# A change to a kernel

A Trainium2 kernel in raw Bass. Each change is traced through the code before it is run; then its result is given, and at the end why.

## The inputs

From the reference program:

~~~python
D_MODEL = 1024
BATCH = 1
SEQ = 1024
DEPTH = 1
N_MEM = 256
EPS = 1e-5
NEG_INF = -1e30
H_A = 8
HD_A = 64
D_A = H_A * HD_A
WIN_DIL = ((128, 1), (512, 4), (2048, 16))
BLK = 128
D_B = D_MODEL - D_A
S5_CH = 16
S5_G = D_B // S5_CH
S5_P = 64
D_IN = 3 * D_A + D_B
NUM_BUCKETS = 32
REL_MAX_DIST = 2048
H_X = 4
HD_X = 128
D_X = H_X * HD_X
N_EXPERTS = 32
TOP_K = 4
D_FF = D_MODEL
SWIGLU_ALPHA = 1.702
SWIGLU_LIMIT = 7.0
MOE_BLOCK = 128
kernel_name = "hybrid_dilated_s5_moe_trunk"
_drawn_inputs = setup_inputs
def setup_inputs(seed: int = 0) -> dict:
    key = jax.random.key(seed)
    ks = iter(jax.random.split(key, 40))
    def nrm(shape, scale):
        return scale * jax.random.normal(next(ks), shape, jnp.float32)
    def gain(shape):
        return 1.0 + nrm(shape, 0.01)
    L = DEPTH
    n_idx = jnp.arange(S5_P, dtype=jnp.float32)
    return {
        "x": nrm((BATCH, SEQ, D_MODEL), 1.0),
        "mem": nrm((BATCH, N_MEM, D_MODEL), 1.0),
        "rel_bias": nrm((NUM_BUCKETS, H_A), 0.2),
        "norm_mix": gain((L, D_MODEL)),
        "w_in": nrm((L, D_MODEL, D_IN), D_MODEL ** -0.5),
        "s5_a_re": -0.5 + nrm((L, S5_G, S5_P), 0.01),
        "s5_a_im": math.pi * n_idx + nrm((L, S5_G, S5_P), 0.01),
        "s5_b_re": nrm((L, S5_G, S5_P, S5_CH), (2 * S5_CH) ** -0.5),
        "s5_b_im": nrm((L, S5_G, S5_P, S5_CH), (2 * S5_CH) ** -0.5),
        "s5_c_re": nrm((L, S5_G, S5_CH, S5_P), (2 * S5_P) ** -0.5),
        "s5_c_im": nrm((L, S5_G, S5_CH, S5_P), (2 * S5_P) ** -0.5),
        "s5_log_dt": jax.random.uniform(next(ks), (L, S5_G), jnp.float32,
                                        math.log(1e-3), math.log(1e-1)),
        "s5_d": nrm((L, D_B), 1.0),
        "w_glu": nrm((L, D_B, D_B), D_B ** -0.5),
        "b_glu": nrm((L, D_B), 0.01),
        "g_out_attn": gain((L, D_A)),
        "g_out_ssm": gain((L, D_B)),
        "w_out": nrm((L, D_MODEL, D_MODEL), D_MODEL ** -0.5),
        "norm_xattn": gain((L, D_MODEL)),
        "norm_mem": gain((L, D_MODEL)),
        "w_xq": nrm((L, D_MODEL, D_X), D_MODEL ** -0.5),
        "w_xkv": nrm((L, D_MODEL, 2 * D_X), D_MODEL ** -0.5),
        "w_xo": nrm((L, D_X, D_MODEL), D_X ** -0.5),
        "norm_moe": gain((L, D_MODEL)),
        "w_router": nrm((L, D_MODEL, N_EXPERTS), D_MODEL ** -0.5),
        "b_router": nrm((L, N_EXPERTS), 0.01),
        "w1": nrm((L, N_EXPERTS, D_MODEL, 2 * D_FF), D_MODEL ** -0.5),
        "b1": nrm((L, N_EXPERTS, 2 * D_FF), 0.01),
        "w2": nrm((L, N_EXPERTS, D_FF, D_MODEL), D_FF ** -0.5),
        "b2": nrm((L, N_EXPERTS, D_MODEL), 0.01),
        "norm_final": gain((D_MODEL,)),
    }
def setup_inputs(seed=0):
    import zlib
    import numpy as np
    out = dict(_drawn_inputs(seed))
    spreads = {}
    factors = {'s5_a_re': 64.0,
     'b_glu': 5.786,
     'g_out_attn': 3.736,
     'g_out_ssm': 3.739,
     'norm_xattn': 8.0,
     'norm_mem': 8.0,
     'b1': 64.0,
     'b2': 64.0,
     'norm_final': 30.762,
     'norm_moe': 8.0,
     'b_router': 8.0}
    for name, (base, spread) in spreads.items():
        noise = np.random.default_rng([zlib.crc32(name.encode()), seed]).standard_normal(out[name].shape)
        drawn = base * np.exp(spread * noise) if base else spread * noise
        out[name] = __import__('jax').numpy.asarray(drawn.astype(out[name].dtype))
    for name, factor in factors.items():
        out[name] = (out[name] * factor).astype(out[name].dtype)
    return out
~~~

## The kernel

This version passes the check below. Parts that the changes do not touch are left out, as marked.

~~~python
import math
from collections import namedtuple
from contextlib import ExitStack
import numpy as np
import concourse.bass as bass
from concourse import mybir
F32 = mybir.dt.float32
I32 = mybir.dt.int32
U32 = mybir.dt.uint32
ACT = mybir.ActivationFunctionType
ALU = mybir.AluOpType
AX = mybir.AxisListType
P = 128
E = 32
D = 1024
S = 1024
NB = S // P
KC = D // P
# ... lines 19 to 28 left out
ST = 64
# ... lines 30 to 32 left out
TOPK, F = 4, 1024
LIMIT, ALPHA = 7.0, 1.702
LINE, FAR_LINE, BIAS = 1280, 896, 448
# ... lines 36 to 38 left out
SLOTS = ((16,), (0,), (30, 31)) + tuple((r,) for i in range(1, 14) for r in (i, 30 - i)) + ((15,), (14,))
SLOT_WIDTH = tuple(RANK_WIDTH[r[0]] if len(r) == 1 else P for r in SLOTS)
NS = len(SLOTS)
# ... lines 42 to 48 left out
ONEHOT_ROWS = NUM_BUCKETS + 1
# ... lines 50 to 67 left out
        self.eng, self.sem, self.n = eng, sem, 0
    def step(self, ins):
        self.n += 1
        ins.then_inc(self.sem, 1)
        return self.n
    def link(self, ins):
        self.eng.wait_ge(self.sem, self.step(ins))
def memory(nc, ctx):
    m = {}
    def at(name, kib, shape, dt=F32):
        t = nc.alloc_sbuf_tensor_at(name, shape, dt, offset=BASE + int(kib * KB))
        m[name] = t
        return t
# ... lines 81 to 185 left out
    at("idxf", 154.75, [P, NB, 8])
    at("gates", 155, [P, NB, TOPK])
    at("gsum", 155.25, [P, 2, NB])
# ... lines 189 to 194 stand in the diff
    at("at_row", 48.125, [P, NB])
# ... lines 196 to 248 left out
    m["ps"] = ctx.enter_context(nc.psum_tensor("ps", [P, 8, 512], F32))
# ... lines 250 to 253 left out
def root(nc, m, ch, col, width, n=1):
    cols = slice(col, col + n)
# ... lines 256 to 261 left out
        sem(n) for n in ("mem_in", "par_in", "c_in", "b_in", "gain_in", "mix_in", "bn_in", "oh_in"))
    wa_in = [sem(f"wa_in{i}") for i in range(6)]
    line_out, skewed, u_out, U_in, zero_ok, pad_out, k_out, m1_in = (
        sem(n) for n in ("line_out", "skewed", "u_out", "U_in", "zero_ok", "pad_out", "k_out", "m1_in"))
# ... lines 266 to 270 left out
        sem(n) for n in ("lam_ok", "lam_act", "lam_inv", "s5_step", "prep_ok", "tables_ok", "bt_ok", "cp_step"))
    scan_step, ones_row = sem("scan_step"), sem("ones_row")
    scored, maxed, exped, den_step, divided, probs_t, near_ok, far_t, far_ok, valued, squares, normed = (
        sem(n) for n in ("scored", "maxed", "exped", "den_step", "divided", "probs_t", "near_ok", "far_t", "far_ok", "valued", "squares", "normed"))
# ... lines 275 to 279 left out
    banks, at = [], {}
    def plan(name, who):
        at[name] = len(banks)
# ... lines 283 to 418 left out
        def x_out(half, k):
            g = at[("x", half, k)]
            act.wait_ge(t_full, g + 1)
            nc.scalar.activation(m.xnT[:, k, half * 512:(half + 1) * 512], t_bank(g), ACT.Identity, scale=m.g_mix[:, k:k + 1]).then_inc(t_act, 1)
# ... lines 423 to 519 left out
        def x_out(half, k):
            g = at[("x", half, k)]
            dve.wait_ge(t_full, g + 1)
            nc.vector.tensor_scalar(m.xnT[:, k, half * 512:(half + 1) * 512], t_bank(g), m.g_mix[:, k:k + 1], None, ALU.mult).then_inc(t_dve, 1)
# ... lines 524 to 629 left out
        ch = Chain(dve, den_step)
# ... lines 631 to 693 left out
        def transposes(sources, width=P):
            def emit(out):
                for i, src in enumerate(sources):
                    rows = src.shape[0]
                    last = nc.tensor.transpose(out[:, i * width:i * width + rows], src, m.ident[0:rows, 0:rows])
                return last
# ... lines 700 to 766 left out
        def four(operand, width=P):
            def emit(out):
                for n in range(4):
                    lhs, rhs = operand(n)
                    last = nc.tensor.matmul(out[0:width, n * P:(n + 1) * P], lhs, rhs, start=True, stop=True)
                return last
# ... lines 773 to 880 left out
        ch = Chain(pool, s5_step)
# ... lines 882 to 1004 left out
def moe_row(nc, m, b, quarters=range(4)):
    for q in quarters:
        out = m.xn[:, b % 4, WIN * q:WIN * q + WIN].rearrange("p (k r) -> p k r", r=32)
        last = nc.vector.scalar_tensor_tensor(out=out, in0=part(m.h[:, b], q), scalar=m.rs[:, b:b + 1], in1=part(m.g_row[:], q), op0=ALU.mult, op1=ALU.mult)
    return last
def mixer(nc, m, a, sem):
# ... lines 1011 to 1014 left out
        sem(n) for n in ("gelued", "sq_b", "sq_h", "rooted_d", "step_pool", "step_dve", "step_act"))
    summed = sem("summed")
    gated, scaled_b, h_ready, xn_ready, maxed_x, exped_x, px_ready, y_added = (
        sem(n) for n in ("gated", "scaled_b", "h_ready", "xn_ready", "maxed_x", "exped_x", "px_ready", "y_added"))
    groups, at = [], {}
    def plan(name, count, by):
        at[name] = len(groups)
# ... lines 1022 to 1048 left out
    def bank(i):
        return m.ps[:, i % 8, :]
    def copied(eng, i):
        eng.wait_ge(d_dve if groups[i] == "dve" else d_act, groups[:i + 1].count(groups[i]))
# ... lines 1053 to 1070 left out
    def on_sync(sp):
        for n in range(2):
            sp.dma_start(m.wo_a[:, n], chunked(a.w_out[0:D_A], slice(512 * n, 512 * n + 512))).then_inc(wout_in[n], 16)
        for g in range(4):
            sp.dma_start(m.h[32 * g:32 * g + 32], a.x.rearrange("(b i g) d -> g i b d", g=4, i=32)[g]).then_inc(h_in, 16)
        sp.dma_start(m.wglu[:], a.w_glu.rearrange("(k p) n -> p k n", p=P)).then_inc(wglu_in, 16)
        sp.wait_ge(gelued, 8)
        for t in range(T):
            sp.dma_start(a.y_dram[:, :, t, :].rearrange("g c j -> c g j"), m.U[t * CH:(t + 1) * CH]).then_inc(yg_out, 16)
        sp.wait_ge(yg_out, 16 * T)
        sp.dma_start(m.yT[:], a.y_dram.rearrange("(m g) c t j -> (g c) m t j", m=MB)).then_inc(y_in, 16)
        for n in range(2):
            sp.dma_start(m.wo_b[:, n], chunked(a.w_out[D_A:D], slice(512 * n, 512 * n + 512))).then_inc(wout2_in, 16)
        sp.wait_ge(filled, at["PB"])
        sp.dma_start(m.wxq[:], chunked(a.w_xq, slice(0, 512))).then_inc(wxq_in, 16)
        sp.wait_ge(gated, 8)
        sp.dma_start(m.wxo[:], a.w_xo.rearrange("(k p) n -> p k n", p=P)).then_inc(wxo_in, 16)
# ... lines 1088 to 1096 left out
            def emit(out):
                for k in range(kc):
                    last = nc.tensor.matmul(out[:, 0:width], weights(k), moving(k), start=(k == 0), stop=(k == kc - 1))
                return last
            group(emit)
        def transposes(sources):
            def emit(out):
                for n, src in enumerate(sources):
                    last = nc.tensor.transpose(out[:, n * P:(n + 1) * P], src, m.ident[:])
                return last
            group(emit)
        def emit_y(q):
            def emit(out):
                for n in range(4):
                    last = nc.tensor.matmul(out[:, n * P:(n + 1) * P], m.Cp[:, 4 * q + n, CH:CH + P], m.V[:, 0:J, 0, 4 * q + n],
                                            start=True, stop=True)
                return last
# ... lines 1114 to 1158 left out
                def emit(out):
                    for n in range(2):
                        q = 4 * half + 2 * pair + n
                        last = nc.tensor.matmul(out[:, n * N_MEM:(n + 1) * N_MEM], m.qxT[:, hd, q * P:(q + 1) * P], m.kmT[:, hd, :],
                                                start=True, stop=True)
                    return last
# ... lines 1165 to 1180 left out
        ch = Chain(dve, step_dve)
# ... lines 1182 to 1264 left out
        ch = Chain(act, step_act)
# ... lines 1266 to 1309 left out
    def on_gpsimd(pool):
        ch = Chain(pool, step_pool)
# ... lines 1312 to 1331 left out
def router(nc, m, a, sem, mixed):
# ... lines 1333 to 1335 left out
    wr_in, quarters_ok, g_row_in, blank_ok, table_in, table_out, list_in = (
        sem(n) for n in ("wr_in", "quarters_ok", "g_row_in", "blank_ok", "table_in", "table_out", "list_in"))
    filled, r_act, r_dve = sem("r_filled"), sem("r_act"), sem("r_dve")
    step_dve, step_pool = sem("step_dve_r"), sem("step_pool_r")
# ... lines 1340 to 1345 stand in the diff
        if b:
            groups += [("RT", b - 1, 0), ("RT", b - 1, 1)]
        if b >= 2:
            groups.append(("RK", b - 2))
# ... lines 1350 to 1358 stand in the diff
        eng.wait_ge(filled, at[name] + 1)
    def copied(eng, i):
        eng.wait_ge(r_act if by_act[i] else r_dve, by_act[:i + 1].count(by_act[i]))
    def router_weights(act):
        act.dma_start(m.wr[:], a.w_router.rearrange("(k p) e -> p k e", p=P)).then_inc(wr_in, 16)
        act.dma_start(m.br[:], a.b_router.rearrange("(a n) -> a n", a=1).to_broadcast([P, E])).then_inc(wr_in, 16)
    def sums_stored(eng):
        for n in range(4):
            eng.wait_ge(acc_out[n], 48 if n < WIN // P else 32)
    def rows_stored(eng):
        for done in xn_out:
            eng.wait_ge(done, 32)
# ... lines 1371 to 1377 stand in the diff
        sp.dma_start(m.g_row[:], a.norm_moe.rearrange("(a n) -> a n", a=1).to_broadcast([P, D])).then_inc(g_row_in, 16)
# ... lines 1379 to 1385 left out
        sp.wait_ge(sorted_ok, 1)
# ... lines 1387 to 1399 stand in the diff
            copied(act, at[("XO", b, 1)])
# ... lines 1401 to 1425 left out
        exps(NB - 1)
# ... lines 1427 to 1432 stand in the diff
            if i >= 8:
                copied(pe, i - 8)
            emit(bank(*name)).then_inc(filled, 1)
        def output(b, n):
            def emit(out):
                for k in range(H_X):
                    last = nc.tensor.matmul(out, m.oT[:, k, b * P:(b + 1) * P], m.wxo[:, k, n * 512:(n + 1) * 512], start=(k == 0), stop=(k == H_X - 1))
                return last
            fill(("XO", b, n), emit)
        def transposes(b):
            copied(pe, at[("XO", b, 0)])
            copied(pe, at[("XO", b, 1)])
            for half in range(2):
                def emit(out):
                    for i in range(4):
                        k = 4 * half + i
                        last = nc.tensor.transpose(out[:, i * P:(i + 1) * P], m.h[:, b, k * P:(k + 1) * P], m.ident[:])
                    return last
                fill(("RT", b, half), emit)
        def logits(b):
            copied(pe, at[("RT", b, 0)])
            copied(pe, at[("RT", b, 1)])
            def emit(out):
                for k in range(KC):
                    last = nc.tensor.matmul(out[:, 0:E], m.hB[:, b % 4, k, :], m.wr[:, k, :], start=(k == 0), stop=(k == KC - 1))
                return last
            fill(("LG", b), emit)
        def ranks(b):
            pe.wait_ge(masked, b + 1)
            pe.wait_ge(counted, b + 1)
            def emit(out):
                nc.tensor.matmul(out[:, 0:E], m.tri[:], m.maskE[:, b, :], start=True, stop=False)
                return nc.tensor.matmul(out[:, 0:E], m.ones[:], m.cum[:, b, :], start=False, stop=True)
            fill(("RK", b), emit)
# ... lines 1467 to 1480 left out
                logits(b - 1)
# ... lines 1482 to 1497 stand in the diff
        def read(ins):
            ins.then_inc(r_dve, 1)
        def add(b, n):
            ready(dve, "XO", b, n)
# ... lines 1502 to 1505 left out
            read(v.tensor_copy(m.hB[:, b % 4, 4:8, :].rearrange("p k t -> p (k t)"), bank("RT", b, 1)))
# ... lines 1507 to 1510 left out
            read(v.scalar_tensor_tensor(out=logit, in0=bank("LG", b)[:, 0:E], scalar=m.rs[:, b:b + 1], in1=m.br[:], op0=ALU.mult, op1=ALU.add))
# ... lines 1512 to 1524 left out
        def place(b):
            ready(dve, "RK", b)
            read(v.tensor_tensor(m.m4[:, b], m.m4[:, b], bank("RK", b)[:, 0:E].unsqueeze(1).to_broadcast([P, TOPK, E]), ALU.mult))
            copied(dve, at[("RK", b)])
            ch.link(v.reduce_sum(m.rank[:, b, :], m.m4[:, b], AX.X))
            rank, low, high, first = (m.ranki[:, i, b, :] for i in range(4))
            ch.link(v.tensor_copy(rank, m.rank[:, b, :]))
            ch.step(v.tensor_scalar(low, rank, P - 1, 8, ALU.bitwise_and, ALU.logical_shift_left))
            ch.link(v.tensor_scalar(high, rank, 7, None, ALU.logical_shift_right))
            ch.link(v.tensor_tensor(low, low, high, ALU.bitwise_or))
            v.tensor_tensor(m.place[:, b, :], low, first, ALU.bitwise_or).then_inc(placed, 1)
            dve.wait_ge(exped, b + 1)
            ch.link(v.reciprocal(m.gsum[:, 1, b:b + 1], m.gsum[:, 0, b:b + 1]))
            v.tensor_scalar(m.rec[:, b, :, 1], m.gates[:, b, :], m.gsum[:, 1, b:b + 1], None, ALU.mult).then_inc(placed, 1)
        def rows(b, quarters=range(4)):
# ... lines 1540 to 1566 left out
        place(NB - 2)
# ... lines 1568 to 1574 stand in the diff
        copied(dve, at[("TOT",)])
        for r in range(4):
            top = m.ranked[:, 8 * r:8 * r + 8]
            ch.link(v.max(top, key[r % 2]))
            if r < 3:
# ... lines 1580 to 1587 stand in the diff
        for slot, width in enumerate(SLOT_WIDTH):
# ... lines 1589 to 1606 stand in the diff
        g.memset(m.xg0[:], 0.0)
        ch = Chain(pool, step_pool)
        ch.link(g.memset(m.blank[:], 0))
        g.iota(m.blank[:, :, 0].rearrange("p (n w) -> p n w", w=2), [[0, E * NB // 2], [P, 2]], base=DUMP, channel_multiplier=1).then_inc(blank_ok, 1)
# ... lines 1611 to 1615 left out
        g.affine_select(out=m.tri[:], in_=m.tri[:], compare_op=ALU.is_gt, fill=0.0, base=0, pattern=[[1, P]],
                        channel_multiplier=-1).then_inc(consts, 1)
        g.iota(m.iota_e[:], [[1, E]], base=0, channel_multiplier=0, allow_small_or_imprecise_dtypes=True).then_inc(consts, 1)
        ready(pool, "XO", 0, 0)
        g.iota(m.qcol_i[:], [[0, 1]], base=0, channel_multiplier=1).then_inc(consts, 1)
        g.iota(m.rev[:], [[-1, E]], base=E - 1, channel_multiplier=0, allow_small_or_imprecise_dtypes=True).then_inc(consts, 1)
        g.iota(m.at_row[:], [[P, NB]], base=0, channel_multiplier=1, allow_small_or_imprecise_dtypes=True).then_inc(consts, 1)
# ... lines 1623 to 1628 stand in the diff
        last.then_inc(consts, 1)
        def scatter(b):
            pool.wait_ge(placed, 2 * b + 2)
            for k in range(TOPK):
# ... lines 1633 to 1636 left out
        for b in range(NB):
# ... lines 1638 to 1640 left out
            root(nc, m, ch, b, D).then_inc(rooted, 1)
# ... lines 1642 to 1650 stand in the diff
    return "columns" if i < 8 or s != NS - 1 else "rows"
def piece_source(a, form, i, e):
    if form == "columns":
# ... lines 1654 to 1669 left out
    return tile[:] if form == "columns" else tile[:].rearrange("p k n -> p (k n)").rearrange("p (k n) -> p k n", n=512)
# ... lines 1671 to 1674 left out
def load_rows(sp, m, a, s, e, sem, row=0, first=True):
    if first:
        for r in range(4):
# ... lines 1678 to 1684 stand in the diff
    rest = [w - P for w in SLOT_WIDTH]
    tiles_of = [2 if x else 1 for x in wide]
    tile0 = [sum(tiles_of[:s]) for s in range(NS + 1)]
    JF = F // P
    row_in = [sem("row_in0"), sem("row_in1")]
    gathered, scattered = [sem("gathered0"), sem("gathered1")], [sem("scattered0"), sem("scattered1")]
    high_in, low_ok, pair_in, pair_out = sem("high_in"), sem("low_ok"), sem("pair_in"), sem("pair_out")
    block_in, block_sq, block_root, block_ok, block_out, gfin_in = (
        sem(n) for n in ("block_in", "block_sq", "block_root", "block_ok", "block_out", "gfin_in"))
    tail_in, tail_idx, tail_sum, tail_sq, tail_root, tail_ok, tail_out, root_step, spilled = (
        sem(n) for n in ("tail_in", "tail_idx", "tail_sum", "tail_sq", "tail_root", "tail_ok", "tail_out", "root_step", "spilled"))
# ... lines 1696 to 1699 left out
    l2_full, l2_dve, o_ready, idx_ok, col_ok, init_f, need_ok = (
        sem(n) for n in ("l2_full", "l2_dve", "o_ready", "idx_ok", "col_ok", "init_f", "need_ok"))
    turned = sem("turned")
    more = {n: sem("more_" + n) for n in ("idx", "in", "xt", "xc", "w", "row", "l1", "glu", "sig", "act", "at", "ac", "l2", "o", "out", "free", "seen")}
    groups, at = [], {}
    def plan(name, who):
        at[name] = len(groups)
# ... lines 1707 to 1711 left out
    blocks_of = [4 if half == 0 else -(-rest[s] // 32) for s in range(NS) for half in range(tiles_of[s])]
# ... lines 1713 to 1737 left out
    def sent(eng, q):
        if q >= 0:
            eng.wait_ge(scattered[q % 2], 16 * sum(sent_of[p] for p in range(q + 1) if p % 2 == q % 2))
# ... lines 1741 to 1747 stand in the diff
        i = (n - PIECE0[s]) // len(SLOTS[s])
# ... lines 1749 to 1754 left out
    def on_sync(sp):
        regs = [sp.alloc_register(f"expert_sp{i}") for i in range(4)]
        sp.wait_ge(init_f, 8)
        for s in range(NS):
            experts = []
# ... lines 1760 to 1763 left out
            if not turned_out[s]:
# ... lines 1765 to 1767 left out
                for i, e in enumerate(experts):
                    load_rows(sp, m, a, s, e, row_in[s % 2], 2 * i, paired[s])
            if s == 0:
                sp.dma_start(m.gfin[:], a.norm_final.rearrange("(a n) -> a n", a=1).to_broadcast([P, D])).then_inc(gfin_in, 16)
                sp.dma_start(m.high[ST:P], m.gate_l[0:ST]).then_inc(high_in, 16)
                for r in range(4):
                    sp.dma_start(m.sel[32 * r:32 * r + 1, 0:ST], m.ones[0:1, 0:ST]).then_inc(high_in, 16)
                    sp.dma_start(m.sel[32 * r + 2:32 * r + 3, ST:P], m.ones[0:1, ST:P]).then_inc(high_in, 16)
                for r in (2, 3):
                    sp.dma_start(m.sel[32 * r + 1:32 * r + 2, :], m.ones[0:1, :]).then_inc(high_in, 16)
# ... lines 1778 to 1800 left out
        with sp.If(sp.snap(flag, min_val=0, max_val=1) > 0):
# ... lines 1802 to 1826 left out
    def on_gpsimd(pool):
        g = nc.gpsimd
        last_row, last_token, last_quarter = pool.to_reg(S + WIN - 1), pool.to_reg(S - 1), pool.to_reg(4 * S - 1)
        last_part = pool.to_reg(4 * (S + WIN) - 1)
# ... lines 1831 to 1837 stand in the diff
                pool.reg_load(reg, m.slot_e[0:1, rank:rank + 1])
                experts.append(pool.snap(reg, min_val=0, max_val=E - 1))
            e = experts[0]
# ... lines 1841 to 1847 left out
            if paired[s]:
                pool.wait_ge(high_in, 16 * 11)
                for i, x in enumerate(experts):
                    g.tensor_copy(m.gx[:, c, 0, 2 * i:2 * i + 2], m.idx_q[:].rearrange("p e w b -> p (e w b)")[:, bass.ds(x * NB, 2)]).then_inc(idx_ok if i else low_ok, 1)
                    g.tensor_copy(m.sx[:, c, i:i + 1], m.idx_s[:, bass.ds(x * NB, 1)]).then_inc(idx_ok if i else low_ok, 1)
                g.tensor_tensor(m.low[:, 1:2], m.gate_l[:, bass.ds(e * NB, 1)], m.low[:, 0:1], ALU.mult).then_inc(low_ok, 1)
                pool.wait_ge(low_ok, 3 * paired[:s + 1].count(True))
# ... lines 1855 to 1862 stand in the diff
                g.tensor_copy(m.gs[:, c, :], m.gate_l[:, bass.ds(e * NB, 2)]).then_inc(idx_ok, 1)
            elif wide[s]:
# ... lines 1865 to 1873 stand in the diff
                if q >= 2:
                    pool.wait_ge(turned, q - 1)
                pool.wait_ge(idx_ok, 3 * s + 1)
                for b in range(blocks_of[q]):
                    pool.indirect_dma_start(xg[q % 2][:, b, :], None, xn_quarters, bass.IndirectOffsetOnAxis(m.gx[:, s % 3, half, b:b + 1], 0),
                                            bounds_check=last_quarter, oob_is_err=False).then_inc(gathered[q % 2], 16)
        def scatter(s):
            for half in range(tiles_of[s]):
# ... lines 1882 to 1893 left out
                if paired[s]:
# ... lines 1895 to 1897 left out
                    pool.indirect_dma_start(a.acc_dram, bass.IndirectOffsetOnAxis(m.sx[0:ST, s % 3, 1:2], 0), orow[q % 2][ST:P, :], None,
                                            bounds_check=last_row, oob_is_err=True, compute_op=ALU.add).then_inc(scattered[q % 2], 16)
# ... lines 1900 to 1910 stand in the diff
                gather(s + 1)
# ... lines 1912 to 1920 left out
        ch = Chain(pool, root_step)
# ... lines 1922 to 1935 left out
        with pool.If(pool.snap(flag, min_val=0, max_val=1) > 0):
# ... lines 1937 to 1965 left out
    def on_tensor(pe):
        group = [0]
        def put(emit):
            n = group[0]
            if n >= 2:
                t_copied(pe, n - 2)
# ... lines 1972 to 1977 stand in the diff
            pe.wait_ge(m.w_in[n % RING], 16 * (n // RING + 1))
        def rows_by_weights(s, i, bank, moved, half):
            shared = len(SLOTS[s])
# ... lines 1981 to 1984 left out
            for k in range(4):
                for x, view in enumerate(views):
                    cols = slice(ST * x, ST * x + ST) if shared == 2 else slice(0, P)
# ... lines 1988 to 2034 left out
        def act_in(s, c):
            pe.wait_ge(acted, acts_before[s] + c + 1)
            def emit(out):
                for i in range(4):
                    last = nc.tensor.transpose(out[:, P * i:P * i + P], m.act[:, c, i * P:(i + 1) * P], m.ident[:])
                return last
            put(emit)
        def broad(s):
            W = SLOT_WIDTH[s]
            x_ready(s)
            for j in range(JF):
                bank = m.ps[:, j % 4, :]
# ... lines 2047 to 2050 left out
                for part in range(2):
# ... lines 2052 to 2054 left out
                    view = piece_view(m, "columns", s, i)
                    for k in range(KC):
# ... lines 2057 to 2062 stand in the diff
            def second(j, ks):
                i = 8 + j // 2
# ... lines 2065 to 2078 left out
            second(1, range(6, KC))
# ... lines 2080 to 2087 stand in the diff
        pe.reg_load(flag, m.need_any[0:1, 0:1])
        with pe.If(pe.snap(flag, min_val=0, max_val=1) > 0):
            count, left = pe.alloc_register("count_pe"), pe.alloc_register("left_pe")
# ... lines 2091 to 2134 left out
    def begin():
        v = nc.vector
        v.memset(m.xg1[:], 0.0).then_inc(init_f, 1)
        v.memset(m.outT[:], 0.0).then_inc(init_f, 1)
# ... lines 2139 to 2146 stand in the diff
            for half in range(tiles_of[s]):
                q = tile0[s] + half
                rows_gathered(dve, q)
                if half == 0 and s:
                    dve.wait_ge(l1_full, l1_before[s])
                n = blocks_of[q]
                src = xg[q % 2][:, 0:n].rearrange("p b (k r) -> p k b r", r=32)
                dst = m.xT[:, :, half * P:half * P + 32 * n].rearrange("p k (b t) -> p k b t", t=32)
                v.transpose(dst, src).then_inc(turned, 1)
        steps = [0]
        def link(ins):
            steps[0] += 1
            ins.then_inc(step_f, 1)
            dve.wait_ge(step_f, steps[0])
        def joined(s):
            for c in range(2):
# ... lines 2163 to 2168 left out
                v.tensor_scalar(lin, m.ps[:, 2 + c, :], LIMIT + 1, 1.0 - LIMIT, ALU.min, ALU.max).then_inc(l1_free, 1)
                dve.wait_ge(swished, acts_before[s] + c + 1)
                link(v.tensor_tensor(sg, sg, glu, ALU.mult))
                if paired[:s].count(True):
# ... lines 2173 to 2178 stand in the diff
            def front(j):
                bank, b, i = m.ps[:, j % 4, :], (j // 2) % 2, j % 2
# ... lines 2181 to 2193 left out
            for p in range(4):
                front(2 * p)
# ... lines 2196 to 2201 stand in the diff
            dve.wait_ge(o_turned, turns_before[s])
            for j in range(KC):
                dve.wait_ge(l2_full, l2_before[s] + j + 1)
                v.tensor_scalar(m.outT[:, j, 0:C], m.ps[:, 4 + j % 2, 0:C], m.b2s[:, col, j:j + 1], None, ALU.add).then_inc(l2_dve, 1)
            dve.wait_ge(l2_dve, l2_dve_before[s + 1])
            for half in range(tiles_of[s]):
                q = out_tile(s, half)
                sent(dve, q - 2)
                n = blocks_of[q]
                src = m.outT[:, :, half * P:half * P + 32 * n].rearrange("p k (b t) -> p k b t", t=32)
# ... lines 2212 to 2228 stand in the diff
            else:
# ... lines 2230 to 2264 left out
        with dve.If(dve.snap(flag, min_val=0, max_val=1) > 0):
# ... lines 2266 to 2270 left out
            with dve.Fori(0, E) as s:
                dve.reg_load(reg, m.slot_e[0:1, bass.ds(s, 1)])
                with dve.Fori(0, NB) as w:
                    dve.reg_load(left, m.need[0:1, bass.ds(s * NB + w, 1)])
                    with dve.If(dve.snap(left, min_val=0, max_val=1) > 0):
# ... lines 2276 to 2289 left out
                        for q in range(4):
                            for k in range(KC):
                                bank, col, row = 6 + q // 2, P * (2 * (q % 2) + k // 4), 32 * (k % 4)
# ... lines 2293 to 2312 left out
    def on_scalar(act):
# ... lines 2314 to 2376 left out
        with act.If(act.snap(flag, min_val=0, max_val=1) > 0):
# ... lines 2378 to 2392 left out
            act.reg_mov(count, 0)
# ... lines 2394 to 2410 stand in the diff
        router_weights(act)
        mixer_scalar(act)
        router_scalar(act)
# ... lines 2414 to 2432 left out
def hybrid_trunk_kernel(nc, aps):
    aps = dict(aps, **{name: nc.dram_tensor(name, shape, F32).ap() for name, shape in _SCRATCH.items()})
# ... lines 2435 to 2440 left out
            def sem(name):
                held.append(nc.alloc_semaphore(name=name))
                return held[-1]
# ... lines 2444 to 2454 left out
def kernel(**inputs):
# ... lines 2456 to 2467 left out
    aps["onehot"] = nc.dram_tensor("in_onehot", (ONEHOT_ROWS, LINE), F32, kind="ExternalInput").ap()
    aps["out"] = nc.dram_tensor("out_0", (1, S, D), F32, kind="ExternalOutput").ap()
# ... lines 2470 to 2472 left out
~~~

## The check

Each version is built for the chip and then run in the instruction-level simulator with its race detector on. The run must end, and the outputs must be finite and agree with the reference within bounds. A version can fail by a data race, a semaphore race, a deadlock, NaN or inf, wrong values, a read of memory that it has not written, or a refusal by the build. The simulator fills memory that was never written with NaN and refuses most reads of bytes that still belong to an earlier tile.

## Change 1, to the kernel above

~~~diff
--- before.py
+++ after.py
@@ -189,6 +189,13 @@
     at("rank", 155.5, [P, NB, TOPK])
     at("ranki", 155.75, [P, 4, NB, TOPK], I32)
     at("tokf", 158, [P, 2, E, 2])
+    at("picked_of", 156.5, [P, 2, NB, TOPK])
+    at("row_of", 156.875, [P, NB])
+    at("chosen", 157, [P, 1])
+    at("iota_row", 157.25, [P, P])
+    at("onehot", 178, [P, NB, P])
+    at("first_rows", 182, [P, D])
+    at("chosen_f", 49.25, [1, 1])
     at("blank", 199, [P, E * NB, 2], I32)
     at("list", 162, [P, E * NB, 2])
     at("widths", 48, [P, E])
@@ -1340,6 +1347,7 @@
     weights_ok, consts, squared, rooted, xn_ok, diffed, exped, masked, counted, placed, sorted_ok, listed, quartered, idx_q_ok = (
         sem(n) for n in ("weights_ok", "consts", "squared_r", "rooted_r", "xn_ok", "diffed", "exped_r", "masked", "counted", "placed",
                          "sorted_ok", "listed", "quartered", "idx_q_ok"))
+    named, picked, spread_full, spread_read = sem("named"), sem("picked"), sem("spread_full"), sem("spread_read")
     groups = []
     for b in range(NB):
         groups.append(("XO", b, 0))
@@ -1350,9 +1358,10 @@
         groups.append(("XO", b, 1))
         if b:
             groups.append(("LG", b - 1))
-    groups += [("RT", NB - 1, 0), ("RT", NB - 1, 1), ("RK", NB - 2), ("LG", NB - 1), ("RK", NB - 1), ("TOT",), ("QI",)]
+    groups += [("RT", NB - 1, 0), ("RT", NB - 1, 1), ("RK", NB - 2), ("LG", NB - 1), ("TOT",), ("RK", NB - 1), ("EB",),
+               ("SX", 0), ("SX", 1), ("ST", 0), ("ST", 1)]
     at = {name: i for i, name in enumerate(groups)}
-    by_act = [name[0] == "RT" and name[2] == 0 for name in groups]
+    by_act = [name[0] == "RT" and name[2] == 0 or name == ("ST", 0) for name in groups]
     def bank(*name):
         return m.ps[:, at[name] % 8, :]
     def ready(eng, *name):
@@ -1371,7 +1380,7 @@
     def store_xn(eng, b):
         eng.wait_ge(xn_ok, b + 1)
         eng.dma_start(a.xn_dram[b * P:(b + 1) * P], m.xn[:, b % 4]).then_inc(xn_out[b % 4], 16)
-    def on_sync(sp, first_rows):
+    def on_sync(sp):
         sp.wait_ge(blank_ok, 1)
         sp.dma_start(a.table_dram.rearrange("(p n) c -> p n c", p=P), m.blank[:].bitcast(F32)).then_inc(table_in, 16)
         scored_all(sp)
@@ -1387,13 +1396,11 @@
         first = sp.alloc_register("expert_first")
         sp.reg_load(first, m.slot_e[0:1, SLOTS[0][0]:SLOTS[0][0] + 1])
         for i in range(PRELOADED):
-            if i == 0:
-                sp.wait_ge(list_in, 16)
-            if i == 4:
-                first_rows(sp)
+            if i == 6:
                 rows_stored(sp)
-            if i == 4:
                 sums_stored(sp)
+            if i == 8:
+                copied(sp, at[("SX", 1)])
             load_piece(sp, m, a, 0, i, sp.snap(first, min_val=0, max_val=E - 1))
     def on_scalar(act):
         def square(b):
@@ -1427,6 +1434,8 @@
         store_xn(act, NB - 1)
         act.wait_ge(table_out, 16 * NB * TOPK)
         act.dma_start(m.list[:], a.table_dram.rearrange("(p n) c -> p n c", p=P)).then_inc(list_in, 16)
+        ready(act, "ST", 0)
+        nc.scalar.activation(m.xT[:, 0:4, 0:P], bank("ST", 0).rearrange("p (k t) -> p k t", t=P), ACT.Copy).then_inc(r_act, 1)
     def on_tensor(pe):
         def fill(name, emit):
             i = at[name]
@@ -1482,16 +1491,47 @@
         transposes(NB - 1)
         ranks(NB - 2)
         logits(NB - 1)
-        ranks(NB - 1)
         pe.wait_ge(counted, NB + 1)
         fill(("TOT",), lambda out: nc.tensor.matmul(out[:, 0:E], m.ones[:], m.cum[:, NB, :], start=True, stop=True))
+        ranks(NB - 1)
+        pe.wait_ge(named, 1)
+        fill(("EB",), lambda out: nc.tensor.matmul(out[:, 0:1], m.ones[0:1, :], m.chosen_f[:], start=True, stop=True))
+        def select(n):
+            def emit(out):
+                for b in range(NB):
+                    pe.wait_ge(picked, b + 1)
+                    last = nc.tensor.matmul(out, m.onehot[:, b, :], m.h[:, b, n * 512:(n + 1) * 512], start=(b == 0), stop=(b == NB - 1))
+                return last
+            fill(("SX", n), emit)
+        def selected_transposes(n):
+            copied(pe, at[("SX", n)])
+            def emit(out):
+                for i in range(4):
+                    k = 4 * n + i
+                    last = nc.tensor.transpose(out[:, i * P:(i + 1) * P], m.first_rows[:, k * P:(k + 1) * P], m.ident[:])
+                return last
+            fill(("ST", n), emit)
+        select(0)
+        select(1)
+        selected_transposes(0)
+        selected_transposes(1)
+    def selected(eng):
+        copied(eng, at[("ST", 0)])
+        copied(eng, at[("ST", 1)])
+    def spread_lists(pe):
         pe.wait_ge(listed, 2)
         pe.wait_ge(consts, 7)
-        def quarters(out):
-            for b in range(4):
-                last = nc.tensor.matmul(out[:, P * b:P * b + P], m.spread[:, b, :], m.tokf[:].rearrange("p a e w -> p (a e w)"), start=True, stop=True)
-            return last
-        fill(("QI",), quarters)
+        for b in range(4):
+            last = nc.tensor.matmul(m.ps[:, 7, P * b:P * b + P], m.spread[:, b, :], m.tokf[:].rearrange("p a e w -> p (a e w)"), start=True, stop=True)
+        last.then_inc(spread_full, 1)
+    def read_lists(dve):
+        v = nc.vector
+        dve.wait_ge(spread_full, 1)
+        lists = m.ps[:, 7, :].rearrange("p (b a e w) -> p a b e w", b=4, a=2, w=2)
+        v.tensor_scalar(m.idx_q[:].rearrange("p e w b -> p b e w"), lists[:, 0], 4.0, m.qcol[:, 0:1], ALU.mult, ALU.add).then_inc(idx_q_ok, 1)
+        v.tensor_copy(m.gate_q[:].rearrange("p e w b -> p b e w"), lists[:, 1]).then_inc(spread_read, 1)
+        v.tensor_copy(m.idx_s[:], m.list[:].bitcast(I32)[:, :, 0]).then_inc(spread_read, 1)
+        v.tensor_copy(m.gate_l[:], m.list[:, :, 1]).then_inc(spread_read, 1)
     def on_vector(dve, begin_experts):
         ch = Chain(dve, step_dve)
         v = nc.vector
@@ -1568,7 +1608,6 @@
         rows(NB - 2)
         choose(NB - 1)
         rows(NB - 1, range(2))
-        place(NB - 1)
         ready(dve, "TOT")
         key = (m.key[:, 0], m.key[:, 1])
         read(v.scalar_tensor_tensor(out=key[0], in0=bank("TOT")[0:1, 0:E], scalar=float(E), in1=m.rev[:], op0=ALU.mult, op1=ALU.add))
@@ -1580,8 +1619,26 @@
                 ch.link(v.match_replace(key[(r + 1) % 2], top, key[r % 2], -1.0))
         ch.link(v.tensor_copy(m.slot_i[:], m.ranked[:]))
         v.tensor_scalar(m.slot_e[:], m.slot_i[:], E - 1, E - 1, ALU.bitwise_and, ALU.bitwise_xor).then_inc(sorted_ok, 1)
+        dve.wait_ge(sorted_ok, 1)
+        v.tensor_copy(m.chosen_f[:], m.slot_e[0:1, SLOTS[0][0]:SLOTS[0][0] + 1]).then_inc(named, 1)
+        place(NB - 1)
+        after, of_chosen = m.picked_of[:, 0], m.picked_of[:, 1]
+        sums_stored(dve)
+        ch.step(v.tensor_scalar(after, m.rank[:], 1.0, None, ALU.add))
+        ready(dve, "EB")
+        read(v.tensor_copy(m.chosen[:], bank("EB")[:, 0:1]))
+        copied(dve, at[("EB",)])
+        dve.wait_ge(ch.sem, ch.n)
+        ch.link(v.scalar_tensor_tensor(out=of_chosen, in0=m.idxf[:, :, 0:TOPK], scalar=m.chosen[:, 0:1], in1=after, op0=ALU.is_equal, op1=ALU.mult))
+        ch.link(v.reduce_sum(m.row_of[:], of_chosen, AX.X))
+        dve.wait_ge(consts, 8)
+        for b in range(NB):
+            v.tensor_scalar(m.onehot[:, b, :], m.iota_row[:], m.row_of[:, b:b + 1], m.rs[:, b:b + 1], ALU.is_equal, ALU.mult).then_inc(picked, 1)
         rows(NB - 1, range(2, 4))
-        dve.wait_ge(consts, 7)
+        def selected_rows(n):
+            ready(dve, "SX", n)
+            cols = slice(n * 512, (n + 1) * 512)
+            read(v.tensor_tensor(m.first_rows[:, cols], bank("SX", n), m.g_row[:, cols], ALU.mult))
         row = m.quarter_row[:, 0:1]
         ch.step(v.memset(m.within[:], 1.0))
         ch.link(v.scalar_tensor_tensor(out=row, in0=m.qcol[:, 0:1], scalar=-32.0, in1=m.at_row[:, 0:1], op0=ALU.mult, op1=ALU.add))
@@ -1589,18 +1646,16 @@
             if width > P and width % 32:
                 v.tensor_scalar(m.within[:, slot, 1, (width - P) // 32:(width - P) // 32 + 1], row, float(width % 32), None, ALU.is_lt)
         dve.wait_ge(table_in, 16)
-        sums_stored(dve)
+        selected_rows(0)
+        dve.wait_ge(picked, NB)
         begin_experts()
+        selected_rows(1)
+        ready(dve, "ST", 1)
+        read(v.tensor_copy(m.xT[:, 4:8, 0:P], bank("ST", 1).rearrange("p (k t) -> p k t", t=P)))
         dve.wait_ge(list_in, 16)
         token = m.list[:].bitcast(I32)[:, :, 0]
         v.tensor_copy(m.tokf[:, 0], token.rearrange("p (e w) -> p e w", w=NB)[:, :, 0:2]).then_inc(listed, 1)
         v.tensor_copy(m.tokf[:, 1], m.list[:, :, 1].rearrange("p (e w) -> p e w", w=NB)[:, :, 0:2]).then_inc(listed, 1)
-        ready(dve, "QI")
-        lists = bank("QI").rearrange("p (b a e w) -> p a b e w", b=4, a=2, w=2)
-        v.tensor_scalar(m.idx_q[:].rearrange("p e w b -> p b e w"), lists[:, 0], 4.0, m.qcol[:, 0:1], ALU.mult, ALU.add).then_inc(idx_q_ok, 1)
-        read(v.tensor_copy(m.gate_q[:].rearrange("p e w b -> p b e w"), lists[:, 1]))
-        v.tensor_copy(m.idx_s[:], token)
-        v.tensor_copy(m.gate_l[:], m.list[:, :, 1])
     def on_gpsimd(pool):
         g = nc.gpsimd
         last_place = pool.to_reg(P * E * NB - 1)
@@ -1623,6 +1678,7 @@
         g.iota(m.dumpid[:], [[0, 1]], base=DUMP + 1, channel_multiplier=1, allow_small_or_imprecise_dtypes=True)
         g.tensor_copy(m.spread[:].rearrange("p b (q r) -> p b q r", q=4),
                       m.ident[:].rearrange("p (b r) -> p b r", b=4).unsqueeze(2).to_broadcast([P, 4, 4, 32])).then_inc(consts, 1)
+        g.iota(m.iota_row[:], [[1, P]], base=1, channel_multiplier=0, allow_small_or_imprecise_dtypes=True).then_inc(consts, 1)
         for width in sorted(set(RANK_WIDTH)):
             run = slice(RANK_WIDTH.index(width), RANK_WIDTH.index(width) + RANK_WIDTH.count(width))
             last = g.memset(m.widths[:, run], float(width))
@@ -1642,9 +1698,12 @@
         scatter(NB - 2)
         scatter(NB - 1)
         rows_stored(pool)
+    def named_slots(eng):
+        eng.wait_ge(sorted_ok, 1)
     def indexed(eng):
         eng.wait_ge(idx_q_ok, 1)
-    return indexed, router_weights, on_sync, on_scalar, on_tensor, on_vector, on_gpsimd
+        eng.wait_ge(spread_read, 3)
+    return (named_slots, indexed, selected, spread_lists, read_lists), router_weights, on_sync, on_scalar, on_tensor, on_vector, on_gpsimd
 def form_of(s, i):
     if len(SLOTS[s]) == 2:
         return "rows"
@@ -1678,7 +1737,8 @@
             sp.dma_start(m.brow[32 * r + row:32 * r + row + 1, s % 2, :], a.b1[bass.ds(e, 1), 512 * r:512 * r + 512]).then_inc(sem, 16)
     for r in range(2):
         sp.dma_start(m.crow[32 * r + row:32 * r + row + 1, s % 2, :], a.b2[bass.ds(e, 1), 512 * r:512 * r + 512]).then_inc(sem, 16)
-def experts(nc, m, a, sem, indexed):
+def experts(nc, m, a, sem, routed):
+    named_slots, indexed, selected, spread_lists, read_lists = routed
     wide = [w > P for w in SLOT_WIDTH]
     paired = [len(r) == 2 for r in SLOTS]
     turned_out = [not paired[s] and s != NS - 1 for s in range(NS)]
@@ -1741,7 +1801,7 @@
     def out_tile(s, half):
         return tile0[s] + half
     def rows_gathered(eng, q):
-        eng.wait_ge(gathered[q % 2], 16 * sum(blocks_of[p] for p in range(q + 1) if p % 2 == q % 2))
+        eng.wait_ge(gathered[q % 2], 16 * sum(blocks_of[p] for p in range(1, q + 1) if p % 2 == q % 2))
     rows_in = [sum(12 if paired[t] else 2 for t in range(s + 1) if not turned_out[t] and t % 2 == s % 2) for s in range(NS)]
     def piece_used(eng, n):
         s = max(t for t in range(NS) if PIECE0[t] <= n)
@@ -1831,7 +1891,12 @@
         acc_quarters = a.acc_dram.rearrange("s (q c) -> (s q) c", q=4)
         xn_quarters = a.xn_dram.rearrange("s (q c) -> (s q) c", q=4)
         regs = [pool.alloc_register(f"expert_pool{i}") for i in range(4)]
-        def columns(s, now=None):
+        def biases(s, e):
+            c = s % 3
+            g.tensor_copy(m.b1s[:, c, :], m.b1T[:, bass.ds(e * 16, 16)]).then_inc(col_ok, 1)
+            if turned_out[s]:
+                g.tensor_copy(m.b2s[:, c, :], m.b2T[:, bass.ds(e * KC, KC)]).then_inc(col_ok, 1)
+        def columns(s):
             experts = []
             for i, rank in enumerate(SLOTS[s]):
                 reg = regs[2 * (s % 2) + i]
@@ -1855,8 +1920,6 @@
                 g.tensor_tensor(m.gs[:, c, 0:1], m.low[:, 1:2], m.high[:, bass.ds(experts[1] * NB, 1)], ALU.add).then_inc(idx_ok, 1)
                 return
             g.tensor_copy(m.gx[:, c].rearrange("p w b -> p (w b)"), m.idx_q[:].rearrange("p e w b -> p (e w b)")[:, bass.ds(e * NB, NB)]).then_inc(idx_ok, 1)
-            if now:
-                now()
             g.tensor_copy(m.sx[:, c, :], m.idx_s[:, bass.ds(e * NB, 2)]).then_inc(idx_ok, 1)
             gates = m.gate_q[:].rearrange("p e w b -> p (e w b)")[:, bass.ds(e * NB, NB)]
             if not turned_out[s]:
@@ -1865,9 +1928,8 @@
                 g.tensor_tensor(m.gs4[:, c].rearrange("p w b -> p (w b)"), gates, m.within[:, s].rearrange("p w b -> p (w b)"), ALU.mult).then_inc(idx_ok, 1)
             else:
                 g.tensor_copy(m.gs4[:, c].rearrange("p w b -> p (w b)"), gates).then_inc(idx_ok, 1)
-            g.tensor_copy(m.b1s[:, c, :], m.b1T[:, bass.ds(e * 16, 16)]).then_inc(col_ok, 1)
-            if turned_out[s]:
-                g.tensor_copy(m.b2s[:, c, :], m.b2T[:, bass.ds(e * KC, KC)]).then_inc(col_ok, 1)
+            if s:
+                biases(s, e)
         def gather(s):
             for half in range(tiles_of[s]):
                 q = tile0[s] + half
@@ -1900,11 +1962,13 @@
                     continue
                 pool.indirect_dma_start(a.acc_dram, bass.IndirectOffsetOnAxis(m.sx[0:rows, s % 3, half:half + 1], 0), orow[q % 2][0:rows, :], None,
                                         bounds_check=last_row, oob_is_err=True, compute_op=ALU.add).then_inc(scattered[q % 2], 16)
-        def first_rows():
-            gather(0)
-            pool.wait_ge(init_f, 8)
+        named_slots(pool)
+        first = pool.alloc_register("expert_pool_first")
+        pool.reg_load(first, m.slot_e[0:1, SLOTS[0][0]:SLOTS[0][0] + 1])
+        pool.wait_ge(init_f, 8)
+        biases(0, pool.snap(first, min_val=0, max_val=E - 1))
         indexed(pool)
-        columns(0, first_rows)
+        columns(0)
         columns(1)
         for s in range(NS):
             if s + 1 < NS:
@@ -1972,6 +2036,9 @@
             emit(t_bank(n)).then_inc(t_full, 1)
             group[0] += 1
         def x_ready(s):
+            if s == 0:
+                selected(pe)
+                return
             pe.wait_ge(turned, tile0[s + 1])
         def piece_ready(s, i):
             n = PIECE0[s] + i
@@ -2057,6 +2124,8 @@
                         last = nc.tensor.matmul(bank[:, part * WIN:part * WIN + W], view[:, k, (j % 2) * P:(j % 2 + 1) * P], m.xT[:, k, 0:W],
                                                 start=(k == 0), stop=(k == KC - 1))
                 last.then_inc(l1_full, 1)
+                if s == 0 and j == 1:
+                    spread_lists(pe)
             if not turned_out[s]:
                 second_by_rows(s)
                 return
@@ -2080,8 +2149,9 @@
             for j in range(2, KC):
                 pe.wait_ge(l2_dve, l2_dve_before[s] + j - 1)
                 second(j, range(KC))
-        pe.wait_ge(init_f, 8)
         for s in range(NS):
+            if s == 1:
+                pe.wait_ge(init_f, 8)
             (joined if paired[s] else broad)(s)
         flag = pe.alloc_register("more_pe")
         pe.wait_ge(need_ok, 4)
@@ -2139,8 +2209,6 @@
         v.memset(m.sel[:], 0.0).then_inc(init_f, 1)
         v.memset(m.high[:], 0.0).then_inc(init_f, 1)
         v.tensor_scalar(m.low[:, 0:1], m.at_row[:, 0:1], float(ST), None, ALU.is_lt).then_inc(init_f, 1)
-        v.memset(m.brow[:], 1.0).then_inc(init_f, 1)
-        v.memset(m.crow[:], 0.0).then_inc(init_f, 1)
     def on_vector(dve):
         v = nc.vector
         def x_out(s):
@@ -2173,6 +2241,17 @@
                     before = max(t for t in range(s) if paired[t])
                     dve.wait_ge(t_full, at[("A", before, c)] + 1)
                 v.tensor_tensor(m.act[:, c, :], lin, sg, ALU.mult).then_inc(acted, 1)
+        def shortfalls():
+            start, width = (t.to_broadcast([1, E, NB]) for t in (m.at_row[0:1, :].unsqueeze(1), m.widths[0:1, :].unsqueeze(2)))
+            link(v.tensor_scalar(m.slot_i[:], m.slot_i[:], 5, None, ALU.logical_shift_right))
+            v.tensor_copy(m.held_f[:], m.slot_i[:]).then_inc(need_ok, 1)
+            v.tensor_tensor(m.lim[:], start, width, ALU.max).then_inc(need_ok, 1)
+            dve.wait_ge(need_ok, 2)
+            link(v.tensor_tensor(m.over[:], m.held_f[:].unsqueeze(2).to_broadcast([1, E, NB]), m.lim[:], ALU.is_gt))
+            link(v.scalar_tensor_tensor(out=m.lim[:], in0=start, scalar=float(P), in1=width, op0=ALU.add, op1=ALU.is_gt))
+            link(v.tensor_tensor(m.over[:], m.over[:], m.lim[:], ALU.mult))
+            v.tensor_copy(m.need[:], m.over[:].rearrange("p e w -> p (e w)")).then_inc(need_ok, 1)
+            v.reduce_max(m.need_any[:], m.over[:].rearrange("p e w -> p (e w)"), AX.X).then_inc(need_ok, 1)
         def broad(s):
             C, col = SLOT_WIDTH[s], s % 3
             dve.wait_ge(col_ok, sum(2 if turned_out[t] else 0 if paired[t] else 1 for t in range(s + 1)))
@@ -2196,6 +2275,9 @@
                 if p:
                     back(p - 1)
                 front(2 * p + 1)
+                if s == 0 and p == 0:
+                    read_lists(dve)
+                    shortfalls()
             back(3)
             return C, col
         def second(s, C, col):
@@ -2212,17 +2294,9 @@
                 dst = orow[q % 2][:, 0:n * WIN].rearrange("p (b k r) -> p k b r", k=KC, r=32)
                 v.transpose(dst, src).then_inc(o_turned, 1)
         v.tensor_scalar(lin_bias, lin_bias, 1.0, None, ALU.add).then_inc(init_f, 1)
-        start, width = (t.to_broadcast([1, E, NB]) for t in (m.at_row[0:1, :].unsqueeze(1), m.widths[0:1, :].unsqueeze(2)))
-        link(v.tensor_scalar(m.slot_i[:], m.slot_i[:], 5, None, ALU.logical_shift_right))
-        v.tensor_copy(m.held_f[:], m.slot_i[:]).then_inc(need_ok, 1)
-        v.tensor_tensor(m.lim[:], start, width, ALU.max).then_inc(need_ok, 1)
-        dve.wait_ge(need_ok, 2)
-        link(v.tensor_tensor(m.over[:], m.held_f[:].unsqueeze(2).to_broadcast([1, E, NB]), m.lim[:], ALU.is_gt))
-        link(v.scalar_tensor_tensor(out=m.lim[:], in0=start, scalar=float(P), in1=width, op0=ALU.add, op1=ALU.is_gt))
-        link(v.tensor_tensor(m.over[:], m.over[:], m.lim[:], ALU.mult))
-        v.tensor_copy(m.need[:], m.over[:].rearrange("p e w -> p (e w)")).then_inc(need_ok, 1)
-        v.reduce_max(m.need_any[:], m.over[:].rearrange("p e w -> p (e w)"), AX.X).then_inc(need_ok, 1)
-        x_out(0)
+        v.memset(m.brow[:], 1.0).then_inc(init_f, 1)
+        v.memset(m.crow[:], 0.0).then_inc(init_f, 1)
+        dve.sem_inc(turned, 1)
         for s in range(NS):
             if paired[s]:
                 joined(s)
@@ -2394,17 +2468,15 @@
             for b in range(NB):
                 square(b, again["in"], 16 * NB, again["sq"])
         act.reg_mov(flag, 0)
-    def first_rows(eng):
-        eng.wait_ge(gathered[0], 16 * blocks_of[0])
-    return first_rows, begin, on_sync, on_scalar, on_tensor, on_vector, on_gpsimd
+    return begin, on_sync, on_scalar, on_tensor, on_vector, on_gpsimd
 def phase_def(nc, block, m, a, sem):
     mixed, mixer_sync, mixer_scalar, mixer_tensor, mixer_vector, mixer_gpsimd = mixer(nc, m, a, sem)
-    indexed, router_weights, router_sync, router_scalar, router_tensor, router_vector, router_gpsimd = router(nc, m, a, sem, mixed)
-    first_rows, begin_experts, experts_sync, experts_scalar, experts_tensor, experts_vector, experts_gpsimd = experts(nc, m, a, sem, indexed)
+    routed, router_weights, router_sync, router_scalar, router_tensor, router_vector, router_gpsimd = router(nc, m, a, sem, mixed)
+    begin_experts, experts_sync, experts_scalar, experts_tensor, experts_vector, experts_gpsimd = experts(nc, m, a, sem, routed)
     @block.sync
     def _(sp):
         mixer_sync(sp)
-        router_sync(sp, first_rows)
+        router_sync(sp)
         experts_sync(sp)
     @block.scalar
     def _(act):
~~~

### Trace

**Step 1. The hunks.**
- Memory: adds `picked_of`, `row_of`, `chosen`, `iota_row`, `onehot` (178), `first_rows` (182) and `chosen_f`.
- Router names: adds semaphores `named`, `picked`, `spread_full`, `spread_read`. Group `QI` goes, `TOT` moves before the last `RK`, and `EB`, `SX`, `ST` are added. `by_act` gains `("ST", 0)`.
- Router sync: drops the `list_in` wait and `first_rows`. `rows_stored` and `sums_stored` move to `i == 6`, and `copied(SX, 1)` is added at `i == 8`.
- Router scalar: reads `ST 0` into `xT[:, 0:4]`.
- Router tensor: one-hot selection and transposes. `spread_lists` and `read_lists` become functions on bank 7.
- Router vector: the last `place` moves after the sort. `named`, `chosen`, one-hots and `selected_rows` are added, and the list copies leave for `read_lists`.
- Router gpsimd: adds the `iota_row` increment on `consts`. `indexed` gains `spread_read` 3.
- Experts: `rows_gathered` starts at tile 1, `biases` is split out, `gather(0)` goes, PE's `init_f` wait moves to `s == 1`, the `brow`/`crow` memsets and `shortfalls` move, and `turned` gets a `sem_inc`.
- `phase_def`: passes `routed` instead of `first_rows` and `indexed`.

**Step 2. Memory.** `picked_of` is 256 bytes, 156.5 to 156.75. `row_of` is 32 bytes at 156.875, `chosen` 4 bytes at 157, and `iota_row` 512 bytes, 157.25 to 157.75, below `tokf` at 158. `ranki` ends at 156.25. `onehot` is 4 KiB, 178 to 182, and `first_rows` 4 KiB, 182 to 186. Their neighbours there are left out, so no overlap with them can be argued either way.

**Step 3. Do the group numbers and reads agree?** There are 16 XO, 16 RT, 8 RK and 8 LG groups, plus TOT, EB, two SX and two ST: 54. LG 7 is 46, TOT 47 (bank 7), RK 7 is 48 (bank 0), EB 49 (1), SX 50 and 51 (2, 3), ST 52 and 53 (4, 5). PE fills in that order. DVE reads TOT, RK 7 (in `place(NB - 1)`), EB, SX 0, SX 1, ST 1; ACT reads ST 0 after its RT reads. Each counted increment therefore matches its group.

**Step 4. Can the new chain deadlock?** PE's EB waits `named`, which DVE raises after `sorted_ok`, which needs only TOT. SX waits `picked`; the one-hots need EB and `consts` 8. ST n waits for SX n to be read. `selected_rows(0)` precedes `begin_experts`, and nothing there waits on PE's expert phase. ACT's ST 0 read follows the list DMA, which waits for all scatters; those need `placed` 16, raised by `place(NB - 1)` earlier on DVE. The chain is open-ended, with no cycle.

**Step 5. `consts`.** The printed increments run tri, iota_e, qcol_i, rev, at_row, spread, iota_row, widths. If the omitted lines add none, spread is 6, iota_row 7 and widths 8: PE's wait for 7 covers spread and DVE's wait for 8 covers `iota_row`. With one more omitted, they are 7, 8 and 9, and both waits still cover what they read.

**Step 6. Banks at slot 0.** `selected(pe)` waits until ST 0 and ST 1 are read, so all banks below are free when `broad(0)` writes banks 0 to 3. Bank 7 last held TOT, read before `named`. `spread_lists` writes it after `j == 1` with `listed` 2 waited; each of its four matmuls has start and stop and its own 128 columns. DVE waits `spread_full` before reading. The PSUM page's bank rule is respected here.

**Step 7. `init_f` and `turned`.** `begin` gives xg1, outT, sel, high, low: 5. `on_vector` adds `lin_bias`, `brow` and `crow`: 8. Pool's `biases(0)` waits for 8. `turned` starts at 1 by `sem_inc` in place of tile 0, so tile 2's wait for `turned >= 1` is met. This presumes slot 0 has one tile; `RANK_WIDTH` is left out.

**Step 8. Who relied on `init_f` 8 for more than the memsets?** Before the change, the router's `on_vector` ended with `v.tensor_copy(m.gate_l[:], m.list[:, :, 1])`, and DVE raised the `lin_bias` increment afterwards. So `init_f` 8 also meant that `idx_q`, `gate_q`, `idx_s` and `gate_l` were in place. Now those four are written in `read_lists`, called inside `broad(0)` after `front(0)` and `front(1)`, later than all eight increments. Every reader that relied on `init_f` 8 for them needs a new wait.

**Step 9. Pool as reader.** `indexed(pool)` waits `idx_q_ok` 1 and `spread_read` 3. The three `spread_read` increments are on the `gate_q`, `idx_s` and `gate_l` copies. `columns(0)` and all later Pool reads follow. This reader is covered.

**Step 10. Sync as reader.** The expert `on_sync` reads:
`sp.wait_ge(init_f, 8)`, then in the loop at `s == 0`
`sp.dma_start(m.high[ST:P], m.gate_l[0:ST]).then_inc(high_in, 16)`.
The diff does not touch this. What has Sync waited for by then? In the router: `blank_ok`, `scored_all`, `quarters_ok`, `xn_ok`, `sorted_ok`, `rows_stored`, `sums_stored` and `copied(SX, 1)`. None follows `read_lists`. `init_f` 8 arrives before it.

**Step 11. Could something printed between the wait and the DMA cover it?** `if not turned_out[s]:` guards the row loads; slot 0 is single and not last, so `turned_out[0]` is true and that branch is skipped. Lines 1760 to 1763 are left out, between `experts = []` and that test; they fit the register loads that Pool does in four lines. No printed wait there names `spread_read`.

**Step 12. Timing by hand.** DVE raises `init_f` 8 at `crow`. Sync can then issue the `gate_l` read at once. DVE must still wait for `col_ok` (Pool's `biases(0)`, itself after `init_f` 8) and for `l1_full` of j = 0 and 1, then `spread_full`, before writing `gate_l`. So the DMA reads bytes of `gate_l` that DVE writes later, with neither order enforced. The overview page warns that engines run in parallel and unsynced access to the same memory is a hazard.

**Step 13. Does the result matter?** `m.high[ST:P]` supplies the second expert's gates in the pair slot, `g.tensor_tensor(m.gs[:, c, 0:1], m.low[:, 1:2], m.high[...], ALU.add)`. Pool waits `high_in` 16 * 11, which proves only that the stale copy landed. The copied bytes are whatever `gate_l`'s place held: an earlier tensor's data or unwritten bytes, depending on a layout that is left out.

**Step 14. Other moved reads.** `shortfalls` uses `slot_i`, `widths` and `at_row`; all are written earlier on DVE or covered by `consts`, if widths is the eighth increment. Pieces 0 to 5 now load without `list_in` or `rows_stored`; the ring's offsets are left out, so nothing is claimed there.

**Step 15. Weighing.** The one fault shown by printed lines is Sync's DMA of `gate_l` against DVE's later write in `read_lists`, and it is unordered on every schedule. The unwritten-read and wrong-gate outcomes are consequences that depend on old contents. The forecast is a data race on `gate_l`.

Verdict before the run: it fails with a data race (chance of passing: 6 in 100).

### Result

The version failed with a data race.

~~~text
RaceCondition: Single-core race (core 0)
WRITE(gate_l_176) without proper synchronization with prior op READ(gate_l_176) that updates high_in to 16, but this WRITE only waited on high_in >= 0. The prior op is SDMA packets on HWDGE queue of SP (qSPDynamicHW) engines 0,1,2,3,4,5,6,7,8,9,10,11,12,13,14,15 (#267 on engine 0).
Prior Instruction I-4542 :  SP DMACopy out=[dt.float32@high_197_set+16384:[[256, 64], [1, 256]]] in=[dt.float32@gate_l_176_set:[[256, 64], [1, 256]]] queue=qSPDynamicHW mode=Copy oob_is_err=True cce_op=AluOpType.bypass single_packet=False ant_dge_precooked=False  update:S[high_in]+=16
Current Instruction I-16698 : DVE TensorCopy out=[dt.float32@gate_l_176_set:[[256, 128], [1, 256]]] in=[dt.float32@list_167_set+1:[[512, 128], [2, 256]]]  update:S[spread_read]++1
~~~

## Trying a fix

Steps 8, 10 and 12 found this fault: I-4542 is Sync's `m.high` copy, the READ that updates `high_in` to 16; I-16698 is DVE's `gate_l` copy raising `spread_read`. Sync needs the wait Pool has, `indexed`, immediately before its `gate_l` read; no other printed reader lacks it.

~~~diff
--- before.py
+++ after.py
@@ -1830,4 +1830,5 @@
             if s == 0:
                 sp.dma_start(m.gfin[:], a.norm_final.rearrange("(a n) -> a n", a=1).to_broadcast([P, D])).then_inc(gfin_in, 16)
+                indexed(sp)
                 sp.dma_start(m.high[ST:P], m.gate_l[0:ST]).then_inc(high_in, 16)
                 for r in range(4):
~~~

`spread_read` 3 arrives only with the `gate_l` write, so the DMA reads the new gates. The new risk is a deadlock: Sync now holds back later piece loads until `read_lists`. That needs `j` 0 and 1, which use piece 0, already loaded by the router, and ACT's list DMA, so no cycle shows. Reads in left-out lines or a reused address could still hide a second fault. Chance of passing: 84 in 100.

The patched version passed the check.

The run confirms that `indexed(sp)` orders the `gate_l` read after its write and that no deadlock arises; on a chip it was not run. It cures the fault. Sync's later piece loads now wait for `read_lists` too, and `idx_q_ok` is more than this read needs. The copies into `high` and `sel`, with the same wait before them, could instead follow slot 0's loads. The try was wrong to say that `j` 0 and 1 use piece 0. In `broad`, both values of `part` take the same columns of their `view`, so the gate and linear halves need two pieces. Which two, and that the router has loaded both, rests on left-out lines; the passing run shows only that Sync's new wait closes no cycle.

## Why change 1 failed

The deciding rule is the overview page's in the Trainium skill: engines run in parallel, and unsynchronised access to the same memory is a hazard. Before the change the router's `gate_l` copy preceded the `lin_bias` increment in DVE's program, so `init_f` 8 also ordered Sync's read. A chip would be harmed too (not run): `high` could take old bytes, and paired slots add them into `gs` as gates.

The trace in hindsight. The forecast before the first run was right. Steps 8, 10 and 12 decided it, and they hold: the lost meaning of `init_f` 8, Sync's unchanged wait, and the later DVE copy. Recounted: 54 groups with `TOT` at 47 in bank 7; `init_f` 5 + 3 = 8; `high_in` 1 + 8 + 2 = 11; `placed` 16.

Step 12's `l1_full` wait rests on left-out lines of `front`. Step 11 infers the register loads. Step 7 presumes one tile in slot 0, and step 5 allows for unseen increments.

The message settles steps 11 and 12: no left-out wait ordered the pair. Step 13's stale gates stay not run. Steps 2 and 14 left layout and ring offsets open; the patched version passes with them unchanged, which settles the check only. The trace named no second fault, and the run showed none.

To carry over. When a change moves a write past a semaphore that used to imply it, list every reader of that buffer on every queue, DMA sources included, and check that each is still ordered after the write's new place, by a wait or, on the write's own engine, by an explicit drain. Here Pool got the new wait through `indexed(pool)` while Sync kept `init_f`.
